# A change to a kernel

A Trainium2 kernel in raw Bass. Each change is traced through the code before it is run; then its result is given, and at the end why.

## The inputs

From the reference program:

~~~python
D_MODEL = 1024
BATCH = 1
SEQ = 128
DEPTH = 2
DEC_BATCH = 1
DEC_SEQ = 512
PAST_LEN = 128
GRID_W = 64
ROPE_BASE = 10000.0
EPS = 1e-6
Q_BLOCK = 128
DA_HEADS = 4
DA_DH = 64
DA_OUT = DA_HEADS * 2 * DA_DH
MLA_HEADS = 8
MLA_Q_RANK = 256
MLA_KV_RANK = 128
MLA_NOPE = 64
MLA_ROPE = 32
MLA_V = 64
MLA_OUT = MLA_HEADS * MLA_V
SWA_HEADS = 8
SWA_KV_HEADS = 2
SWA_DH = 64
WINDOW = 128
W_BLOCK = 128
SWA_OUT = SWA_HEADS * SWA_DH
IN_SIZES = (DA_OUT, DA_OUT, DA_OUT, MLA_Q_RANK, MLA_KV_RANK, MLA_ROPE,
            SWA_HEADS * SWA_DH, SWA_KV_HEADS * SWA_DH, SWA_KV_HEADS * SWA_DH)
IN_COLS = 3 * DA_OUT + MLA_Q_RANK + MLA_KV_RANK + MLA_ROPE + SWA_HEADS * SWA_DH + 2 * SWA_KV_HEADS * SWA_DH
N_EXPERTS = 16
EXPERT_FF = 1024
CAPACITY_FACTOR = 2
kernel_name = 'hybrid_flow_prefix_diffmla_swa_ec'
~~~

The reference program's inputs, by name, type and shape:

~~~text
x_prompt: float32 [1, 128, 1024]
x_sample: float32 [1, 512, 1024]
cache_da_k: float32 [1, 2, 128, 4, 128]
cache_da_v: float32 [1, 2, 128, 4, 128]
cache_mla_ckv: float32 [1, 2, 128, 128]
cache_mla_krope: float32 [1, 2, 128, 32]
cache_swa_k: float32 [1, 2, 128, 2, 64]
cache_swa_v: float32 [1, 2, 128, 2, 64]
c: float32 [1, 1024]
c_ctx: float32 [1024]
w_ada: float32 [2, 1024, 6144]
b_ada: float32 [2, 6144]
norm1: float32 [2, 1024]
norm2: float32 [2, 1024]
w_in: float32 [2, 1024, 2720]
da_lq1: float32 [2, 64]
da_lk1: float32 [2, 64]
da_lq2: float32 [2, 64]
da_lk2: float32 [2, 64]
da_subln: float32 [2, 128]
mla_q_norm: float32 [2, 256]
mla_w_qb: float32 [2, 256, 768]
mla_kv_norm: float32 [2, 128]
mla_w_kvb: float32 [2, 128, 1024]
swa_sink: float32 [2, 8]
w_gate: float32 [2, 1024, 3072]
w_br_da: float32 [2, 512, 1024]
w_br_mla: float32 [2, 512, 1024]
w_br_swa: float32 [2, 512, 1024]
w_o: float32 [2, 1024, 1024]
w_router: float32 [2, 1024, 16]
w_ff1: float32 [2, 16, 1024, 1024]
w_ff3: float32 [2, 16, 1024, 1024]
w_ff2: float32 [2, 16, 1024, 1024]
final_norm: float32 [1024]
~~~

## The kernel

This version passes the check below. Parts that the changes do not touch are left out, as marked.

~~~python
import math
from contextlib import ExitStack
import numpy as np
import concourse.bass as bass
from concourse import mybir
FP32 = mybir.dt.float32
FP32R = mybir.dt.float32r
ALU = mybir.AluOpType
ACT = mybir.ActivationFunctionType
AX = mybir.AxisListType
P = 128
D = 1024
KT = D // P
DEPTH = 2
NLAT, NPR, NCTX = 512, 128, 128
# ... lines 16 to 18 left out
LT = NLAT // P
# ... lines 20 to 34 left out
NE, FF = 16, 1024
CAP_L, CAP_P = 2 * NLAT // NE, 2 * NPR // NE
CAP = CAP_L + CAP_P
PAIRS = NE // 2
SLOTS_P = NE * CAP_P
NEG = -1.0e30
RING = 6
HALF = 4
# ... lines 43 to 117 left out
PAIR_CHUNKS = 2 * 12
# ... lines 119 to 122 left out
def _turns(parts):
    at, out = 0, {}
    for name, n in parts:
        out[name] = at
# ... lines 127 to 133 stand in the diff
    ("mla_heads", MLA_N + 3 * MH), ("mla_out", 16), ("sw_q", 4), ("sw_k", 1), ("sw_rot", 5), ("sw_v", TT),
    ("sw_s", SW_N), ("sw_out", 16), ("o", 8), ("norm2", 1), ("router", 1), ("gather_p", 2),
    ("pairs", 0)])
MM["combine_p"] = _mm_dense + PAIRS * PAIR_MM
# ... lines 138 to 140 left out
TR, _t_dense = _turns([
    ("cols", 1), ("ada", 1), ("da_ctx", 1), ("da_new", 1), ("da", DA_N + TT), ("mla_ctx", 1), ("mla_new", 1),
    ("mla", MLA_N + TT), ("sw_ctx", 1), ("sw_new", 1), ("sw", SW_N + TT), ("h_tok", TT), ("aff", 1),
    ("pos", 1), ("hot_p", 1), ("pairs", 0)])
T_LAYER = _t_dense + PAIRS * PAIR_T
OO, _o_dense = _turns([("da", DA_N), ("mla", MLA_N), ("sw", SW_N), ("pairs", 0)])
# ... lines 147 to 149 left out
AF0, AF1, BF0, BF1, AO, BO = range(6)
UNITS = 2
SPLITS = 4
UK = HALF // UNITS
# ... lines 154 to 160 stand in the diff
    h, t = divmod(i, TT)
    return MM["mla_heads"] + 3 + h * (TT + 3) + t + (3 if t >= 2 and h < MH - 1 else 0)
def mla_prep(h):
# ... lines 164 to 188 left out
def build(nc, a):
    ctx = ExitStack()
    with ctx:
        place = {}
        def sb(name, shape):
            cols_ = int(np.prod(shape[1:]))
            t = nc.alloc_sbuf_tensor_at(name, shape, FP32, offset=arena_at + place["end"])
            place[name] = arena_at + place["end"]
            place["end"] += (cols_ * 4 + 31) // 32 * 32
            assert place["end"] <= ARENA * 4, place["end"]
            return t
        def rounded(name, host, at, shape):
            return nc.alloc_sbuf_tensor_at(name, shape, FP32R, offset=place[host] + 4 * at)
        ARENA = 53184
        arena_at = (nc.sbuf_base + 31) // 32 * 32
        ctx.enter_context(nc.sbuf_tensor("arena", [P, ARENA], FP32))
        place["end"] = 0
        def sem(name):
            return ctx.enter_context(nc.semaphore(name))
        ring = [sb(f"ring{i}", [P, HALF, 512]) for i in range(RING)]
# ... lines 209 to 212 left out
        SCRATCH = 15872
        scratch = sb("scratch", [P, SCRATCH])
        pt = sb("pt", [P, 2, T])
        tmp = [sb(f"tmp{i}", [P, T]) for i in range(3)]
        rstd = tmp_r = sb("rstd", [P, T])
        const = sb("const", [P, CONST_COLS])
        rows = sb("rows", [NROWS, P])
# ... lines 220 to 226 stand in the diff
        ctx_in = sb("ctx_in", [P, 352])
        new_out = sb("new_out", [P, 512])
        stat = sb("stat", [P, 64])
        wr = sb("wr", [P, KT, NE])
        pos_t = sb("pos_t", [P, TT, NE])
        aff = sb("aff", [P, TT, NE])
        def c_(name, rows_=slice(0, P)):
# ... lines 234 to 238 left out
        def view(at, *shape):
            n = int(np.prod(shape))
            assert at + n <= SCRATCH, (at, shape)
            v = scratch[:, at:at + n]
            if len(shape) == 1:
                return v
            if len(shape) == 2:
                return v.rearrange("p (a b) -> p a b", b=shape[1])
            return v.rearrange("p (a b c) -> p a b c", b=shape[1], c=shape[2])
        ident = c_("ident")
        ones = c_("ones")
        da_q, da_k = view(0, 4, T), view(2560, 4, KEYS)
# ... lines 251 to 257 stand in the diff
        ml_k = [view(6400 + i * KEYS, KEYS) for i in range(2)]
        ml_otok = view(7936, TT, 512)
        ml_p = [view(10496 + i * T, T) for i in range(2)]
        ml_o = view(2048, 4, T)
        sw_q, sw_kraw = view(0, 4, T), view(2560, KEYS)
        sw_k = view(3328, 2, KEYS)
# ... lines 264 to 270 stand in the diff
        w_hi = [rounded(f"w_hi{i}", "h", i * UK * 512, [P, UK, 512]) for i in range(SPLITS)]
        x_hi = [rounded("xa_hi", "scratch", 6144, [P, KT, CAP]), rounded("xb_hi", "scratch", 7424, [P, KT, P])]
        x_lo = [rounded("xa_lo", "scratch", 6784, [P, KT, CAP]), rounded("xb_lo", "scratch", 8448, [P, KT, P])]
# ... lines 274 to 284 stand in the diff
        ROWS_OF = (CAP, P)
        LAT_OF = (slice(0, CAP_L), slice(P - CAP_L, P))
        PR_OF = (slice(CAP_L, CAP), slice(0, CAP_P))
        aff_e, work_e, mask_e = view(9472, T), view(10112, T), view(10752, T)
        cum_e = view(11392, T)
        ones_e, top8 = view(12032, T), view(12672, 8)
        mm = [ctx.enter_context(nc.psum_tensor(f"mm{i}", [P, 1024], FP32)) for i in range(2)]
        tp = ctx.enter_context(nc.psum_tensor("tp", [P, 1024], FP32))
        oo = [ctx.enter_context(nc.psum_tensor(f"oo{i}", [P, 512], FP32)) for i in range(2)]
        slot_in = [sem(f"slot{i}_in") for i in range(RING)]
        chunks_free = sem("chunks_free")
        mm_full = [sem(f"mm{i}_full") for i in range(2)]
        mm_empty = [sem(f"mm{i}_empty") for i in range(2)]
        t_full, t_empty = sem("t_full"), sem("t_empty")
        o_full = [sem(f"o{i}_full") for i in range(2)]
        o_empty = [sem(f"o{i}_empty") for i in range(2)]
        const_in, x_in = sem("const_in"), sem("x_in")
        small_in, ctx_kin, ctx_vin, sw_vin, wr_in = (sem("small_in"), sem("ctx_kin"), sem("ctx_vin"),
                                                     sem("sw_vin"), sem("wr_in"))
        small_free, layer_free = sem("small_free"), sem("layer_free")
        cols_ready, silu_e, silu_ready, mod_ready = (sem("cols_ready"), sem("silu_e"), sem("silu_ready"),
                                                     sem("mod_ready"))
        lam_e, lam_e_done = sem("lam_e"), sem("lam_e_done")
        sq_ready, sq_used, var_ready, r0_ready = sem("sq_ready"), sem("sq_used"), sem("var_ready"), sem("r0_ready")
        scaled, h_ready = sem("scaled"), sem("h_ready")
        da_roped, da_kctx_sent, nm_ready, p_mixed = (sem("da_roped"), sem("da_ctx_done"), sem("nm_ready"),
                                                     sem("p_mixed"))
        new_ready, new_sent, v_sent = sem("new_ready"), sem("new_sent"), sem("v_sent")
        ss_ready, o_ready = sem("ss_ready"), sem("o_ready")
        rs_ln, rs_done = sem("rs_ln"), sem("rs_done")
        e_ready, merged_ready = sem("e_ready"), sem("merged_ready")
        c_normed, kr_ready, mq_roped = sem("c_normed"), sem("kr_ready"), sem("mq_roped")
        sw_kready, sw_roped = sem("sw_kready"), sem("sw_roped")
        sink_in, sink_e = sem("sink_in"), sem("sink_e")
        x_ready = sem("x_ready")
        lg_ready, lg_e, aff_ready, pos_ready = sem("lg_ready"), sem("lg_e"), sem("aff_ready"), sem("pos_ready")
        hotp_ready, hot_ready, hotw_ready = sem("hotp_ready"), sem("hot_ready"), sem("hotw_ready")
        xhi_ready, xe_ready = sem("xhi_ready"), sem("xe_ready")
# ... lines 323 to 328 stand in the diff
            n = l * MM_USES[j % 2] + j // 2 + 1
            return n if e is None else n + e * (PAIR_MM // 2)
        def t_count(l, j, e):
# ... lines 332 to 336 left out
        def wait_mm_full(eng, l, j, e=None):
            eng.wait_ge(mm_full[j % 2], mm_count(l, j, e))
        def wait_mm_empty(eng, l, j, e=None):
            eng.wait_ge(mm_empty[j % 2], mm_count(l, j, e))
        def wait_mm_read(eng, l, j, e=None):
            eng.wait_ge(mm_empty[j % 2], mm_count(l, j, e) + 1)
        def wait_t_full(eng, l, j, e=None):
            eng.wait_ge(t_full, t_count(l, j, e))
        def wait_t_empty(eng, l, j, e=None):
            eng.wait_ge(t_empty, t_count(l, j, e))
        def wait_t_read(eng, l, j, e=None):
            eng.wait_ge(t_empty, t_count(l, j, e) + 1)
        def wait_o_full(eng, l, j, e=None):
            eng.wait_ge(o_full[j % 2], o_count(l, j, e))
        def wait_o_empty(eng, l, j, e=None):
            eng.wait_ge(o_empty[j % 2], o_count(l, j, e))
        def chunk_use(l, i, e=None):
# ... lines 354 to 359 stand in the diff
            sp.dma_start(const[:, :], a["const"]).then_inc(const_in, 16)
            sp.dma_start(tok[:, 0:LT, :], a["x_sample"][0].rearrange("(t p) c -> p t c", p=P)).then_inc(x_in, 16)
            sp.dma_start(tok[:, PRT, :], a["x_prompt"][0]).then_inc(x_in, 16)
# ... lines 363 to 378 left out
            with sp.Fori(0, DEPTH) as l:
# ... lines 380 to 414 left out
                with sp.Fori(0, PAIRS) as e:
# ... lines 416 to 418 left out
                    for half, blocks in ((0, hidden), (1, hidden), (0, out), (1, out)):
                        for w, c0 in blocks:
                            for k0 in (0, HALF):
                                sp.wait_ge(chunks_free, l * LAYER_CHUNKS + e * PAIR_CHUNKS + (i + 1))
                                sp.dma_start(ring[i % RING][:, :, :],
                                             a[w][l, 2 * e + half, k0 * P:(k0 + HALF) * P, c0:c0 + 512]
                                             .rearrange("(k p) c -> p k c", p=P)).then_inc(slot_in[i % RING], 16)
                                i += 1
            sp.wait_ge(y_ready, 2)
            sp.dma_start(a["y_sample"][0].rearrange("(t p) c -> p t c", p=P), tok[:, 0:LT, :]).then_inc(y_sent, 16)
            sp.dma_start(a["y_prompt"][0], tok[:, PRT, :]).then_inc(y_sent, 16)
            sp.wait_ge(y_sent, 32)
            sp.wait_ge(new_sent, DEPTH * NEW_STORES * 16)
            sp.wait_ge(v_sent, DEPTH * 2 * 16)
        @block.gpsimd
# ... lines 434 to 448 stand in the diff
                consumed(MM["da_out"] + 7, 3)
                consumed(MM["da_out"] + 15, 3)
                consumed(MM["mla_in"] + 3, 2)
                consumed(mla_prep(MH - 1) + 2, 2)
# ... lines 453 to 455 left out
                consumed(MM["sw_v"] + TT - 1, 2)
                consumed(MM["sw_out"] + 7, 3)
                consumed(MM["sw_out"] + 15, 3)
                consumed(MM["o"] + 3, 2)
# ... lines 460 to 466 stand in the diff
            pe.wait_ge(const_in, 16)
            pe.wait_ge(x_in, 32)
            for t in range(TT):
                pe.wait_ge(t_empty, t + 1)
                for k in range(KT):
                    last = pe.transpose(tp[:, k * P:(k + 1) * P], tok[:, t, k * P:(k + 1) * P], ident)
                last.then_inc(t_full, 1)
# ... lines 474 to 479 left out
            def norm_sum(l, turn, sq0, used0, tiles):
                wait_mm_empty(pe, l, turn)
# ... lines 482 to 487 left out
            def wait_chunks(l, i, n, e=None):
                for c in range(i, i + n):
                    pe.wait_ge(slot_in[c % RING], 16 * chunk_use(l, c, e))
            def weight(i, k, c0, c1):
                return ring[(i + k // HALF) % RING][:, k % HALF, c0:c1]
            def branch_out(l, chunk, turn, o_t):
                for m in range(KT):
# ... lines 495 to 497 left out
                    m0 = (m % 4) * P
# ... lines 499 to 535 left out
            def turn_outputs(l, j, o_tok, ready, n):
# ... lines 537 to 540 left out
                last.then_inc(t_full, 1)
# ... lines 542 to 551 left out
            with pe.Fori(0, DEPTH) as l:
                pe.wait_ge(small_in, l * SMALL_LOADS * 16 + SMALL_LOADS * 16)
                wait_t_empty(pe, l, TR["cols"])
                pe.transpose(tp[:, 0:NROWS], rows[:, :], ident[0:NROWS, 0:NROWS]).then_inc(t_full, 1)
# ... lines 556 to 567 stand in the diff
                pe.sem_inc(pe_waited, 1)
                for m in range(48):
                    last = pe.transpose(tp[:, 2 * m:2 * m + 2], ada_row[0:2, m * P:(m + 1) * P], ident[0:2, 0:2])
                last.then_inc(t_full, 1)
                norm_sum(l, MM["norm1"], 0, 0, KT)
                pe.wait_ge(ctx_kin, l * 64 + 64)
                wait_t_empty(pe, l, TR["da_ctx"])
                for m in range(4):
                    last = pe.transpose(tp[:, m * P:(m + 1) * P], da_ctx[:, m * P:(m + 1) * P], ident)
                last.then_inc(t_full, 1)
                pe.wait_ge(h_ready, l * 2 + 1)
                c = FIRST["in"]
                for name, cc in (("da_q", c), ("da_k", c + 2)):
                    wait_chunks(l, cc, 2)
                    for m in range(4):
                        j = MM[name] + m
                        wait_mm_empty(pe, l, j)
                        product(mm[j % 2], lambda k: weight(cc, k, m * P, (m + 1) * P), lambda k: h[:, k, :], KT)\
                            .then_inc(mm_full[j % 2], 1)
# ... lines 587 to 808 left out
                for g in range(2):
# ... lines 810 to 815 left out
                    last.then_inc(mm_full[j % 2], 1)
# ... lines 817 to 820 left out
                last.then_inc(t_full, 1)
                def gather(turn, g, e, of):
                    if g == 0:
                        pe.wait_ge(hot_ready, l * PAIRS + of + 1)
                    wait_mm_empty(pe, l, turn, e)
                    for k in range(4):
                        for t in range(LT):
                            last = pe.matmul(mm[turn % 2][:, k * P:(k + 1) * P],
                                             tok[:, t, (4 * g + k) * P:(4 * g + k + 1) * P],
# ... lines 830 to 843 stand in the diff
                    j = job_turn(q, last_pair)
                    out = mm[j % 2]
# ... lines 846 to 852 stand in the diff
                            for i, (a_, b_) in enumerate(((hi, w_lo), (lo, w_hi), (hi, w_hi))):
                                last = pe.matmul(out[0:rows_, bank:bank + 512], a_[:, k, 0:rows_],
# ... lines 855 to 860 stand in the diff
                    pe.wait_ge(hid_ready, (l * PAIRS + e) * 4 + (q + 1))
                    wait_t_empty(pe, l, turn, e)
                    for k in range(4):
# ... lines 864 to 875 stand in the diff
                    job(BF1, e, last_pair)
                    wait_t_read(pe, l, t0 + 1, e)
                    job(AO, e, last_pair)
                    turn_hidden(BF0, t0 + 2, e)
                    if not last_pair:
                        gather(m0 + G0, 0, e, e + 1)
                    turn_hidden(BF1, t0 + 3, e)
                    if not last_pair:
# ... lines 884 to 907 stand in the diff
                for k in range(KT):
                    for g in range(2):
                        last = pe.matmul(mm[j % 2][:, k * P:(k + 1) * P], ye_ptok[:, g, k * P:(k + 1) * P],
                                         hotw_pt[:, g, :], start=(g == 0), stop=(g == 1))
                last.then_inc(mm_full[j % 2], 1)
            norm_sum(DEPTH, 0, 0, 0, KT)
            pe.wait_ge(h_ready, DEPTH * 2 + 1)
            for t in range(TT):
# ... lines 916 to 918 left out
                last.then_inc(t_full, 1)
        @block.scalar
        def _(act):
            def copy(out, in_, scale=1.0):
                return act.activation(out, in_, ACT.Copy, scale=scale)
# ... lines 924 to 939 left out
            def gates(l, turn):
                for m in range(KT):
# ... lines 942 to 945 left out
                    act.activation(tmp[m % 2][:, :], mm[j % 2][:, 0:T], ACT.Exp, scale=-1.0).then_inc(mm_empty[j % 2], 1)
            def exps(l, i0, i, j, out, width, sum_at):
                act.wait_ge(nm_ready, l * NM_LAYER + (i0 + i + 1))
                wait_mm_full(act, l, j)
                act.activation(out, mm[j % 2][:, 0:width], ACT.Exp, bias=stat[:, sum_at:sum_at + 1],
                               accum_out=stat[:, sum_at + 16:sum_at + 17])
            with act.Fori(0, DEPTH) as l:
                act.wait_ge(cols_ready, l + 1)
                lo, hi = ROWS["c"][0], ROWS["c_ctx"][1]
# ... lines 955 to 961 stand in the diff
                act.wait_ge(x_ready, l * 2 + 1)
                squares(l, KT, 0, 0, lambda k: x[:, k, :])
                first_rstd(l, 0)
                shifts(l, 0, 0)
                wait_t_full(act, l, TR["da_ctx"])
                copy(da_k[:, :, NLAT:T], tp[:, 0:512].rearrange("p (m t) -> p m t", m=4)).then_inc(t_empty, 1)
                for m in range(4):
                    j = MM["da_q"] + m
                    wait_mm_full(act, l, j)
                    copy(da_q[:, m, :], mm[j % 2][:, 0:T], DH ** -0.5).then_inc(mm_empty[j % 2], 1)
                for m in range(4):
# ... lines 973 to 975 left out
                    copy(da_k[:, m, T:KEYS], mm[j % 2][:, NLAT:T]).then_inc(mm_empty[j % 2], 1)
                for t in range(TT):
                    j = MM["da_v"] + t
                    wait_mm_full(act, l, j)
                    copy(da_v[:, t if t < LT else PRT + 1, :], mm[j % 2][:, 0:512]).then_inc(mm_empty[j % 2], 1)
# ... lines 981 to 993 left out
                def keep_squares(i):
                    o = OO["da"] + i
                    wait_o_full(act, l, o)
                    act.activation(rstd[:, 0:P], oo[o % 2][:, 0:P], ACT.Square,
                                   accum_out=stat[:, 32 + i % 8:33 + i % 8])
# ... lines 999 to 1136 left out
                for t in range(TT):
                    wait_t_full(act, l, TR["h_tok"] + t)
                    copy(tok[:, t, :], tp[:, :]).then_inc(t_empty, 1)
                for g in range(2):
                    j = MM["gather_p"] + g
                    wait_mm_full(act, l, j)
                    copy(xe_p[:, 4 * g:4 * g + 4, :],
                         mm[j % 2][:, :].rearrange("p (k s) -> p k s", k=4)).then_inc(mm_empty[j % 2], 1)
                wait_t_full(act, l, TR["hot_p"])
                copy(hotw_pt.rearrange("p g s -> p (g s)"), tp[:, 0:2 * P]).then_inc(t_empty, 1)
                def hi_of_chunk(n, e, last_pair=False):
                    i = N_DENSE + n
                    for u in range(UNITS):
                        m = UNITS * n + u
                        p = m - SPLITS
                        if p >= 0:
# ... lines 1153 to 1159 stand in the diff
                            .then_inc(w_hi_ready, 1)
                def hi_of_tokens(turn, g, e):
                    wait_mm_full(act, l, turn, e)
                    v = mm[turn % 2][:, 0:512].rearrange("p (k s) -> p k s", k=4)
                    copy(x_hi[0][:, 4 * g:4 * g + 4, LAT_OF[0]], v[:, :, 0:CAP_L])
                    copy(x_hi[1][:, 4 * g:4 * g + 4, LAT_OF[1]], v[:, :, CAP_L:]).then_inc(xhi_ready, 1)
# ... lines 1166 to 1170 left out
                def silu(q, e, last_pair):
                    j = job_turn(q, last_pair)
                    rows_ = ROWS_OF[q // 2]
# ... lines 1174 to 1176 left out
                def hi_of_hidden(q, turn, e):
                    rows_ = ROWS_OF[q // 2]
                    n = q % 2
                    wait_t_full(act, l, turn, e)
                    copy(hid_hi[:, 4 * n:4 * n + 4, 0:rows_],
                         tp[:, 0:512].rearrange("p (k s) -> p k s", k=4)[:, :, 0:rows_]).then_inc(hid_hi_ready, 1)
                def outputs(q, e, last_pair):
                    half = q - AO
                    j = job_turn(q, last_pair)
                    wait_mm_full(act, l, j, e)
# ... lines 1187 to 1208 stand in the diff
                        if n == 17:
                            silu(BF1, e, last_pair)
                        if n == 21:
                            outputs(AO, e, last_pair)
                            hi_of_hidden(BF0, t0 + 2, e)
                            if not last_pair:
                                hi_of_tokens(m0 + G0, 0, e)
                            hi_of_hidden(BF1, t0 + 3, e)
# ... lines 1217 to 1234 stand in the diff
                act.wait_ge(ye_stored, 32 * PAIRS * l + (32 * PAIRS + 32))
                act.dma_start(ye_ptok, a["ye_pr"].rearrange("e s c -> (e s) c").rearrange("(g p) c -> p g c", p=P))\
                    .then_inc(ye_back, 16)
# ... lines 1238 to 1240 left out
            for t in range(TT):
                wait_t_full(act, DEPTH, t)
                copy(tok[:, t, :], tp[:, :]).then_inc(t_empty, 1)
            act.drain()
            act.sem_inc(y_ready, 2)
        @block.vector
        def _(dve):
            def tt(out, in0, in1, op):
                return dve.tensor_tensor(out, in0, in1, op)
            def ts(out, in0, s1, op0, s2=None, op1=None):
                if op1 is None:
                    return dve.tensor_scalar(out, in0, s1, None, op0)
                return dve.tensor_scalar(out, in0, s1, s2, op0, op1)
            def stt(out, in0, s, in1, op0, op1):
                return dve.scalar_tensor_tensor(out=out, in0=in0, scalar=s, in1=in1, op0=op0, op1=op1)
# ... lines 1256 to 1304 left out
            def turn_probs(l, j, i, n):
                wait_t_full(dve, l, j)
                dve.tensor_copy(pt[:, i % 2, 0:n * P], tp[:, 0:n * P]).then_inc(t_empty, 1)
            for t in range(TT):
                dve.wait_ge(t_full, t + 1)
                dve.tensor_copy(x[:, :, t * P:(t + 1) * P],
                                tp[:, :].rearrange("p (k t) -> p k t", k=KT)).then_inc(t_empty, 1)
            dve.memset(ctx_in[:, :], 0.0)
            dve.drain()
            dve.sem_inc(x_ready, 1)
            dve.sem_inc(layer_free, 1)
            with dve.Fori(0, DEPTH) as l:
                wait_t_full(dve, l, TR["cols"])
                dve.tensor_copy(cols[:, :], tp[:, 0:NROWS])
                dve.drain()
                dve.sem_inc(t_empty, 1)
                dve.sem_inc(cols_ready, 1)
                dve.wait_ge(silu_e, l + 1)
                ts(silu_t[:, :], silu_t[:, :], 1.0, ALU.add)
                dve.drain()
                dve.reciprocal(silu_t[:, :], silu_t[:, :])
# ... lines 1326 to 1333 stand in the diff
                dve.tensor_reduce(lam[:, 0:2], bc[:, 0:4 * DH].rearrange("p (g d) -> p g d", g=2)[:, :, 0:DH],
                                  AX.X, ALU.add).then_inc(lam_e, 1)
                dve.wait_ge(lam_e_done, l + 1)
                tt(lam[:, 4:5], lam[:, 3:4], lam[:, 2:3], ALU.subtract)
# ... lines 1338 to 1343 stand in the diff
                   cols[:, b0:b0 + 48].unsqueeze(2).to_broadcast([P, 48, 2]), ALU.add).then_inc(t_empty, 1)
                dve.drain()
                for n, name in enumerate(("norm1", "norm2")):
# ... lines 1347 to 1554 left out
                def f(v):
                    return v.bitcast(FP32)
                def select(of):
                    for half in range(2):
                        last = tt(hot[:, :, half, :], c_("iota").unsqueeze(1).to_broadcast([P, LT, CAP_L]),
                                  pos_t[:, 0:LT, bass.ds(2 * of + half, 1)].to_broadcast([P, LT, CAP_L]),
                                  ALU.is_equal)
                    last.then_inc(hot_ready, 1)
                def weigh(of):
                    for half in range(2):
# ... lines 1565 to 1577 stand in the diff
                    for half in range(2):
                        cs = LAT_OF[half]
                        last = tt(x_lo[half][:, 4 * g:4 * g + 4, cs], v[:, :, half * CAP_L:(half + 1) * CAP_L],
                                  f(x_hi[half][:, 4 * g:4 * g + 4, cs]), ALU.subtract)
                    last.then_inc(mm_empty[turn % 2], 1)
                def lo_of_prompt(of):
                    dve.wait_ge(xhi_ready, (l * PAIRS + of) * 3 + 3)
# ... lines 1585 to 1589 left out
                    dve.sem_inc(xe_ready, 1)
                def hidden(q, e, last_pair):
                    j = job_turn(q, last_pair)
                    rows_ = ROWS_OF[q // 2]
                    n = q % 2
                    dve.wait_ge(silu_out, (l * PAIRS + e) * 4 + (q + 1))
                    tt(hid[0:rows_, n * 512:(n + 1) * 512], mm[j % 2][0:rows_, 512:1024], tmp[n][0:rows_, 0:512],
                       ALU.mult).then_inc(mm_empty[j % 2], 1)
                    dve.drain()
                    dve.sem_inc(hid_ready, 1)
                def lo_of_hidden(q, e):
                    rows_ = ROWS_OF[q // 2]
                    n = q % 2
                    dve.wait_ge(hid_hi_ready, (l * PAIRS + e) * 4 + (q + 1))
# ... lines 1604 to 1628 stand in the diff
                            lo_of_hidden(BF1, e)
# ... lines 1630 to 1641 stand in the diff
                lo_of_chunk(0, 0)
                lo_of_chunk(1, 0)
# ... lines 1644 to 1652 stand in the diff
                    stt(x[:, k, NLAT:T], mm[j % 2][:, k * P:(k + 1) * P], mod[:, 40 + k, 1:2], x[:, k, NLAT:T],
                        ALU.mult, ALU.add)
                dve.drain()
                for s in (mm_empty[j % 2], x_ready, small_free, layer_free):
                    dve.sem_inc(s, 1)
# ... lines 1658 to 1687 left out
~~~

## The check

Each version is built for the chip and then run in the instruction-level simulator with its race detector on. The run must end, and the outputs must be finite and agree with the reference within bounds. A version can fail by a data race, a semaphore race, a deadlock, NaN or inf, wrong values, a read of memory that it has not written, or a refusal by the build. The simulator fills memory that was never written with NaN and refuses most reads of bytes that still belong to an earlier tile. The race detector takes semaphore waits and drains, with what follows from them, as order. Queue order serves between TensorE's matmuls and transposes, except in the row-tile case below; on another engine it does not order a compute instruction's write after an earlier compute instruction's read, whatever the distance. It also counts as data races, when nothing orders them, two engines on one PSUM bank and 32-partition quadrant, reads included; two matmuls from different row tiles of one tiling mode into one bank and quadrant; and two Pool instructions in which different Q7 cores both read or both write the same 16 partitions, the cores being counted from each operand's start partition. A wait on an engine's compute instruction covers its earlier compute instructions. Most reads of SBUF or PSUM bytes last written under another tensor's name are refused, padding included.

## Change 1, to the kernel above

~~~diff
--- before.py
+++ after.py
@@ -127,7 +127,7 @@
         at += n
     return out, at
 DA_N, SW_N, MLA_N = TT * DA_H, TT * SW_H, TT * MH
-PAIR_MM, PAIR_T, PAIR_O = 8, 5, 8
+PAIR_MM, PAIR_T, PAIR_O = 8, 4, 8
 MM, _mm_dense = _turns([
     ("ada", 12), ("norm1", 1), ("da_q", 4), ("da_k", 4), ("da_rot", 8), ("da_v", TT), ("da_s", 2 * DA_N),
     ("da_out", 16), ("mla_in", 4), ("mla_norm", 2), ("kr_rot", 1), ("mla_v", KEY_TILES),
@@ -154,7 +154,12 @@
 PAIR_UNITS = PAIR_CHUNKS * UNITS
 JOB_UNITS = 4 * UNITS
 USED_PAIR = PAIR_UNITS - 6
+ADA_JOB = 2 * UNITS
+ADA_UNITS = 12 * ADA_JOB
+LAYER_UNITS = ADA_UNITS + PAIRS * PAIR_UNITS
+LAYER_USED = ADA_UNITS - 12 + PAIRS * USED_PAIR
 G0, G1 = 5, 6
+COMBINE_AT = JOB_UNITS // 2
 def job_turn(q, last):
     return MM["pairs"] + 2 + (q if q < BO else (5 if last else 7))
 def mla_s(i):
@@ -220,7 +225,9 @@
         cols = sb("cols", [P, NROWS])
         mod = sb("mod", [P, 48, 2])
         gain = sb("gain", [P, 2, KT, 2])
-        silu_c = sb("silu_c", [P, KT, 2])
+        sb("silu_c", [P, 2, KT, 2])
+        c_hi = nc.alloc_sbuf_tensor_at("c_hi", [P, KT, 2], FP32R, offset=place["silu_c"])
+        c_lo = nc.alloc_sbuf_tensor_at("c_lo", [P, KT, 2], FP32R, offset=place["silu_c"] + 8 * KT)
         silu_t = sb("silu_t", [P, 2 * KT])
         bc = sb("bc", [P, 4 * DH + SW_H + 2])
         lam = sb("lam", [P, 8])
@@ -251,7 +258,7 @@
         da_v = view(5632, KEY_TILES, 512)
         da_o = view(8704, 2, 512)
         da_p = [[view(9728 + (2 * i + m) * T, T) for m in range(2)] for i in range(2)]
-        da_ctx = view(9728, 512)
+        da_ctx = view(0, 512)
         cq, ckv = view(0, 2, T), view(1280, KEYS)
         ml_v = view(2048, KEY_TILES, 512)
         ml_q = [view(5120 + i * T, T) for i in range(2)]
@@ -264,7 +271,7 @@
         sw_v = view(4864, KEY_TILES, SW_KV * DH)
         sw_o = view(5632, 2, 512)
         sw_p = [view(6656 + i * 512, 512) for i in range(2)]
-        ada_row = view(0, 6 * D)
+        ada_row = view(9728, 6 * D)
         xe_p = view(0, KT, SLOTS_P)
         ye_ptok = view(0, 2, D)
         w_lo = [rounded(f"w_lo{i}", "scratch", 2048 + i * UK * 512, [P, UK, 512]) for i in range(SPLITS)]
@@ -274,11 +281,13 @@
         hid = view(9472, FF)
         hid_hi = rounded("hid_hi", "h", 2 * CHUNK, [P, KT, P])
         hid_lo = rounded("hid_lo", "scratch", 10496, [P, KT, P])
-        ye = view(11520, D)
+        ye_hi = rounded("ye_hi", "scratch", 11520, [P, D])
+        ye_lo = rounded("ye_lo", "tmp0", 0, [P, D])
         ye_pr = view(12544, D)
         hot = view(13568, LT, 2, CAP_L)
         hotw = view(14080, LT, 2, CAP_L)
-        hotw_t = view(14592, NLAT)
+        hot_t = rounded("hot_t", "scratch", 14592, [P, NLAT])
+        aff_slot = stat[:, 63:64]
         hot_p = view(15104, NE, CAP_P)
         hotw_p = view(15360, NE, CAP_P)
         hotw_pt = view(15616, 2, P)
@@ -323,6 +332,7 @@
         w_hi_ready, w_ready, w_used = sem("w_hi_ready"), sem("w_ready"), sem("w_used")
         silu_out, hid_ready, hid_hi_ready = sem("silu_out"), sem("hid_ready"), sem("hid_hi_ready")
         ye_stored, ye_back, ye_done = sem("ye_stored"), sem("ye_back"), sem("ye_done")
+        ye_hi_ready, aff_slot_ready = sem("ye_hi_ready"), sem("aff_slot_ready")
         y_ready, y_sent = sem("y_ready"), sem("y_sent")
         pe_waited = sem("pe_waited")
         def mm_count(l, j, e):
@@ -354,6 +364,14 @@
             before = LAYER_CHUNKS // RING + (1 if i % RING < LAYER_CHUNKS % RING else 0)
             n = l * before + i // RING + 1
             return n if e is None else n + e * (PAIR_CHUNKS // RING)
+        def pair_part(l, e, m):
+            return l * LAYER_UNITS + e * PAIR_UNITS + (ADA_UNITS + m + 1)
+        def pair_used(l, e, p):
+            return l * LAYER_USED + e * USED_PAIR + (ADA_UNITS - 12 + p - p // JOB_UNITS + 1)
+        def ada_part(l, m):
+            return l * LAYER_UNITS + (m + 1)
+        def ada_used(l, p):
+            return l * LAYER_USED + (p - p // ADA_JOB + 1)
         block = ctx.enter_context(nc.Block())
         @block.sync
         def _(sp):
@@ -434,15 +452,16 @@
         def _(pool):
             pool.sem_inc(chunks_free, RING)
             pool.sem_inc(small_free, 1)
-            for s in (*mm_empty, t_empty, *o_empty, w_used):
+            for s in (*mm_empty, t_empty, *o_empty):
                 pool.sem_inc(s, 1)
             pool.sem_inc(ye_stored, 32)
             with pool.Fori(0, DEPTH) as l:
                 def consumed(turn, n, e=None):
                     wait_mm_full(pool, l, turn, e)
                     pool.sem_inc(chunks_free, n)
-                for b in range(12):
-                    consumed(MM["ada"] + b, 2)
+                for n in range(24):
+                    pool.wait_ge(w_ready, ada_part(l, n * UNITS + UNITS - 1))
+                    pool.sem_inc(chunks_free, 1)
                 consumed(MM["da_q"] + 3, 2)
                 consumed(MM["da_k"] + 3, 2)
                 consumed(MM["da_v"] + TT - 1, 2)
@@ -460,7 +479,7 @@
                 consumed(MM["o"] + 7, 2)
                 with pool.Fori(0, PAIRS) as e:
                     for n in range(PAIR_CHUNKS):
-                        pool.wait_ge(w_ready, (l * PAIRS + e) * PAIR_UNITS + (n + 1) * UNITS)
+                        pool.wait_ge(w_ready, pair_part(l, e, n * UNITS + UNITS - 1))
                         pool.sem_inc(chunks_free, 1)
         @block.tensor
         def _(pe):
@@ -556,12 +575,16 @@
                 pe.wait_ge(silu_ready, l + 1)
                 for b in range(12):
                     j = MM["ada"] + b
-                    wait_chunks(l, 2 * b, 2)
                     wait_mm_empty(pe, l, j)
-                    for k in range(KT):
-                        last = pe.matmul(mm[j % 2][0:2, 0:512], silu_c[:, k, :], weight(2 * b, k, 0, 512),
-                                         start=(k == 0), stop=(k == KT - 1))
-                    last.then_inc(mm_full[j % 2], 1)
+                    for c in range(ADA_JOB):
+                        m = ADA_JOB * b + c
+                        pe.wait_ge(w_ready, ada_part(l, m))
+                        for kk in range(UK):
+                            k = c * UK + kk
+                            for i, (a_, b_) in enumerate(((c_hi, w_lo), (c_lo, w_hi), (c_hi, w_hi))):
+                                last = pe.matmul(mm[j % 2][0:2, 0:512], a_[:, k, :], b_[m % SPLITS][:, kk, :],
+                                                 start=(k == 0 and i == 0), stop=(k == KT - 1 and i == 2))
+                        last.then_inc(mm_full[j % 2] if c == ADA_JOB - 1 else w_used, 1)
                 wait_mm_read(pe, l, MM["ada"] + 10)
                 wait_mm_read(pe, l, MM["ada"] + 11)
                 wait_t_empty(pe, l, TR["ada"])
@@ -830,14 +853,16 @@
                                              hot[:, t, :, :].rearrange("p a s -> p (a s)"),
                                              start=(t == 0), stop=(t == LT - 1))
                     last.then_inc(mm_full[turn % 2], 1)
-                def turn_hot(turn, e, of):
-                    pe.wait_ge(hotw_ready, l * PAIRS + of + 1)
-                    wait_t_empty(pe, l, turn, e)
-                    for t in range(LT):
-                        last = pe.transpose(tp[:, t * P:(t + 1) * P], hotw[:, t, :, :].rearrange("p a s -> p (a s)"),
-                                            ident)
-                    last.then_inc(t_full, 1)
-                def job(q, e, last_pair):
+                def combine(k, of):
+                    if k == 0:
+                        pe.wait_ge(ye_done, l * PAIRS + of + 1)
+                    j = OO["pairs"] + k
+                    wait_o_empty(pe, l, j, of)
+                    for i, y in enumerate((ye_lo, ye_hi)):
+                        last = pe.matmul(oo[j % 2][:, :], y[:, k * P:(k + 1) * P], hot_t[:, :],
+                                         start=(i == 0), stop=(i == 1))
+                    last.then_inc(o_full[j % 2], 1)
+                def job(q, e, last_pair, before=None):
                     half = q % 2 if q >= AO else q // 2
                     rows_ = ROWS_OF[half]
                     hi, lo = (hid_hi, hid_lo) if q >= AO else (x_hi[half], x_lo[half])
@@ -846,7 +871,7 @@
                     wait_mm_empty(pe, l, j, e)
                     for c in range(JOB_UNITS):
                         n = JOB_UNITS * q + c
-                        pe.wait_ge(w_ready, (l * PAIRS + e) * PAIR_UNITS + (n + 1))
+                        pe.wait_ge(w_ready, pair_part(l, e, n))
                         bank = (c // (2 * UNITS)) * 512
                         for kk in range(UK):
                             k = (c % (2 * UNITS)) * UK + kk
@@ -855,6 +880,8 @@
                                                  b_[n % SPLITS][:, kk, :], start=(k == 0 and i == 0),
                                                  stop=(k == KT - 1 and i == 2))
                         last.then_inc(mm_full[j % 2] if c == JOB_UNITS - 1 else w_used, 1)
+                        if before is not None and COMBINE_AT <= n < COMBINE_AT + KT:
+                            combine(n - COMBINE_AT, before)
                 def turn_hidden(q, turn, e):
                     half, n = q // 2, q % 2
                     rows_ = ROWS_OF[half]
@@ -864,12 +891,17 @@
                         last = pe.transpose(tp[:, k * P:k * P + rows_],
                                             hid[0:rows_, (4 * n + k) * P:(4 * n + k + 1) * P],
                                             ident[0:rows_, 0:rows_])
+                    if q == AF0:
+                        pe.wait_ge(hotw_ready, l * PAIRS + e + 1)
+                        for t in range(LT):
+                            last = pe.transpose(tp[:, (LT + t) * P:(LT + t + 1) * P],
+                                                hotw[:, t, :, :].rearrange("p a s -> p (a s)"), ident)
                     last.then_inc(t_full, 1)
-                def pair(e, last_pair=False):
-                    m0, t0 = MM["pairs"] + 2, TR["pairs"] + 1
+                def pair(e, before=None, last_pair=False):
+                    m0, t0 = MM["pairs"] + 2, TR["pairs"]
                     pe.wait_ge(xe_ready, l * PAIRS + e + 1)
-                    job(AF0, e, last_pair)
-                    job(AF1, e, last_pair)
+                    job(AF0, e, last_pair, before)
+                    job(AF1, e, last_pair, before)
                     turn_hidden(AF0, t0, e)
                     job(BF0, e, last_pair)
                     turn_hidden(AF1, t0 + 1, e)
@@ -884,24 +916,14 @@
                         gather(m0 + G1, 1, e, e + 1)
                     wait_t_read(pe, l, t0 + 3, e)
                     job(BO, e, last_pair)
-                    pe.wait_ge(ye_done, l * PAIRS + e + 1)
-                    if last_pair:
-                        wait_t_read(pe, l, TR["pairs"] + 5, e - 1)
-                    for k in range(KT):
-                        j = OO["pairs"] + k
-                        wait_o_empty(pe, l, j, e)
-                        pe.matmul(oo[j % 2][:, :], ye[:, k * P:(k + 1) * P], hotw_t, start=True, stop=True)\
-                            .then_inc(o_full[j % 2], 1)
-                    if not last_pair:
-                        turn_hot(t0 + 4, e, e + 1)
                 gather(MM["pairs"], 0, None, 0)
                 gather(MM["pairs"] + 1, 1, None, 0)
-                turn_hot(TR["pairs"], None, 0)
-                wait_t_read(pe, l, TR["pairs"])
-                pe.sem_inc(pe_waited, 1)
-                with pe.Fori(0, PAIRS - 1) as e:
-                    pair(e)
-                pair(PAIRS - 1, True)
+                pair(0)
+                with pe.Fori(1, PAIRS - 1) as e:
+                    pair(e, e - 1)
+                pair(PAIRS - 1, PAIRS - 2, True)
+                for k in range(KT):
+                    combine(k, PAIRS - 1)
                 pe.wait_ge(ye_back, l * 16 + 16)
                 j = MM["combine_p"]
                 wait_mm_empty(pe, l, j)
@@ -955,7 +977,23 @@
                 act.activation(silu_t[:, :], cols[:, lo:hi], ACT.Exp, scale=-1.0).then_inc(silu_e, 1)
                 act.wait_ge(lam_e, l + 1)
                 act.activation(lam[:, 2:4], lam[:, 0:2], ACT.Exp).then_inc(lam_e_done, 1)
+                def hi_of_ada(b):
+                    for m in range(ADA_JOB * b, ADA_JOB * (b + 1)):
+                        p = m - SPLITS
+                        if p >= 0:
+                            if p % ADA_JOB == ADA_JOB - 1:
+                                wait_mm_full(act, l, MM["ada"] + p // ADA_JOB)
+                            else:
+                                act.wait_ge(w_used, ada_used(l, p))
+                        i, u = divmod(m, UNITS)
+                        if u == 0:
+                            act.wait_ge(slot_in[i % RING], 16 * chunk_use(l, i))
+                        copy(w_hi[m % SPLITS][:, :, :], ring[i % RING][:, u * UK:(u + 1) * UK, :])\
+                            .then_inc(w_hi_ready, 1)
+                hi_of_ada(0)
                 for b in range(12):
+                    if b < 11:
+                        hi_of_ada(b + 1)
                     j = MM["ada"] + b
                     wait_mm_full(act, l, j)
                     copy(ada_row[0:2, b * 512:(b + 1) * 512], mm[j % 2][0:2, 0:512]).then_inc(mm_empty[j % 2], 1)
@@ -1153,7 +1191,7 @@
                             if p % JOB_UNITS == JOB_UNITS - 1:
                                 wait_mm_full(act, l, job_turn(p // JOB_UNITS, last_pair), e)
                             else:
-                                act.wait_ge(w_used, (l * PAIRS + e) * USED_PAIR + (p - p // JOB_UNITS + 2))
+                                act.wait_ge(w_used, pair_used(l, e, p))
                         if u == 0:
                             act.wait_ge(slot_in[i % RING], 16 * chunk_use(l, i, e))
                         copy(w_hi[m % SPLITS][:, :, :], ring[i % RING][:, u * UK:(u + 1) * UK, :])\
@@ -1187,22 +1225,21 @@
                     if half == 0:
                         act.wait_ge(ye_stored, 32 * (l * PAIRS + e) + 32)
                     copy(ye_pr[PR_OF[half], :], mm[j % 2][PR_OF[half], :])
-                    copy(ye[LAT_OF[half], :], mm[j % 2][LAT_OF[half], :]).then_inc(mm_empty[j % 2], 1)
+                    copy(ye_hi[LAT_OF[half], :], mm[j % 2][LAT_OF[half], :], aff_slot[LAT_OF[half], :])\
+                        .then_inc(ye_hi_ready, 1)
                     act.drain()
-                    if half == 1:
-                        act.sem_inc(ye_done, 1)
                     act.dma_start(a["ye_pr"][2 * e + half], ye_pr[PR_OF[half], :]).then_inc(ye_stored, 16)
                 def pair(e, last_pair=False):
-                    m0, t0 = MM["pairs"] + 2, TR["pairs"] + 1
+                    m0, t0 = MM["pairs"] + 2, TR["pairs"]
                     for n in range(2, PAIR_CHUNKS if last_pair else PAIR_CHUNKS + 2):
-                        if n == PAIR_CHUNKS + 1:
-                            outputs(BO, e, last_pair)
                         hi_of_chunk(n, e, last_pair)
                         if n == 5:
                             silu(AF0, e, last_pair)
                         if n == 9:
                             silu(AF1, e, last_pair)
                             hi_of_hidden(AF0, t0, e)
+                            act.activation(hotw[:, :, :, :].rearrange("p t a s -> p (t a s)"), tp[:, NLAT:2 * NLAT],
+                                           ACT.Copy, accum_out=aff_slot).then_inc(aff_slot_ready, 1)
                         if n == 13:
                             silu(BF0, e, last_pair)
                             hi_of_hidden(AF1, t0 + 1, e)
@@ -1217,18 +1254,12 @@
                             if not last_pair:
                                 hi_of_tokens(m0 + G1, 1, e)
                                 hi_of_prompt(e + 1)
-                    if last_pair:
-                        outputs(BO, e, last_pair)
-                    else:
-                        wait_t_full(act, l, t0 + 4, e)
-                        copy(hotw_t, tp[:, 0:NLAT]).then_inc(t_empty, 1)
+                    outputs(BO, e, last_pair)
                 hi_of_chunk(0, 0)
                 hi_of_chunk(1, 0)
                 hi_of_tokens(MM["pairs"], 0, None)
                 hi_of_tokens(MM["pairs"] + 1, 1, None)
                 hi_of_prompt(0)
-                wait_t_full(act, l, TR["pairs"])
-                copy(hotw_t, tp[:, 0:NLAT]).then_inc(t_empty, 1)
                 with act.Fori(0, PAIRS - 1) as e:
                     pair(e)
                 pair(PAIRS - 1, True)
@@ -1326,8 +1357,12 @@
                 dve.drain()
                 for g, name in enumerate(("c", "c_ctx")):
                     lo, hi = ROWS[name]
-                    last = tt(silu_c[:, :, g], silu_t[:, g * KT:(g + 1) * KT], cols[:, lo:hi], ALU.mult)
-                last.then_inc(silu_ready, 1)
+                    tt(silu_t[:, g * KT:(g + 1) * KT], silu_t[:, g * KT:(g + 1) * KT], cols[:, lo:hi], ALU.mult)
+                dve.drain()
+                silu_v = silu_t[:, :].rearrange("p (g k) -> p k g", g=2)
+                dve.tensor_copy(c_hi[:, :, :], silu_v)
+                dve.drain()
+                tt(c_lo[:, :, :], silu_v, c_hi[:, :, :].bitcast(FP32), ALU.subtract).then_inc(silu_ready, 1)
                 tt(bc[:, 0:DH], bc[:, 0:DH], bc[:, DH:2 * DH], ALU.mult)
                 tt(bc[:, 2 * DH:3 * DH], bc[:, 2 * DH:3 * DH], bc[:, 3 * DH:4 * DH], ALU.mult)
                 dve.drain()
@@ -1338,6 +1373,11 @@
                 dve.drain()
                 tt(lam[:, 5:6], lam[:, 4:5], bc[:, 4 * DH + SW_H:4 * DH + SW_H + 1], ALU.subtract)
                 tt(lam[:, 7:8], col("subln"), bc[:, 4 * DH + SW_H + 1:4 * DH + SW_H + 2], ALU.mult)
+                for m in range(ADA_UNITS):
+                    i, u = divmod(m, UNITS)
+                    dve.wait_ge(w_hi_ready, ada_part(l, m))
+                    tt(w_lo[m % SPLITS][:, :, :], ring[i % RING][:, u * UK:(u + 1) * UK, :],
+                       w_hi[m % SPLITS][:, :, :].bitcast(FP32), ALU.subtract).then_inc(w_ready, 1)
                 b0 = ROWS["b_ada"][0]
                 wait_t_full(dve, l, TR["ada"])
                 tt(mod[:, :, :], tp[:, 0:96].rearrange("p (m g) -> p m g", g=2),
@@ -1565,13 +1605,30 @@
                         last = tt(hotw[:, :, half, :], hot[:, :, half, :],
                                   aff[:, 0:LT, bass.ds(2 * of + half, 1)].to_broadcast([P, LT, CAP_L]), ALU.mult)
                     last.then_inc(hotw_ready, 1)
-                def lo_of_chunk(n, e):
+                def spread(k, of):
+                    j = OO["pairs"] + k
+                    wait_o_full(dve, l, j, of)
+                    stt(x[:, k, 0:NLAT], oo[j % 2][:, :], mod[:, 40 + k, 0:1], x[:, k, 0:NLAT], ALU.mult, ALU.add)\
+                        .then_inc(o_empty[j % 2], 1)
+                def outputs(q, e, last_pair):
+                    half = q - AO
+                    j = job_turn(q, last_pair)
+                    rows_ = LAT_OF[half]
+                    dve.wait_ge(ye_hi_ready, (l * PAIRS + e) * 2 + (half + 1))
+                    stt(ye_lo[rows_, :], mm[j % 2][rows_, :], aff_slot[rows_, :], f(ye_hi[rows_, :]),
+                        ALU.mult, ALU.subtract).then_inc(mm_empty[j % 2], 1)
+                    if half == 1:
+                        dve.drain()
+                        dve.sem_inc(ye_done, 1)
+                def lo_of_chunk(n, e, before=None):
                     i = N_DENSE + n
                     for u in range(UNITS):
                         m = UNITS * n + u
-                        dve.wait_ge(w_hi_ready, (l * PAIRS + e) * PAIR_UNITS + (m + 1))
+                        dve.wait_ge(w_hi_ready, pair_part(l, e, m))
                         tt(w_lo[m % SPLITS][:, :, :], ring[i % RING][:, u * UK:(u + 1) * UK, :],
                            f(w_hi[m % SPLITS][:, :, :]), ALU.subtract).then_inc(w_ready, 1)
+                        if before is not None and 0 <= m - SPLITS - COMBINE_AT < KT:
+                            spread(m - SPLITS - COMBINE_AT, before)
                 def lo_of_tokens(turn, g, e, of):
                     dve.wait_ge(xhi_ready, (l * PAIRS + of) * 3 + (g + 1))
                     v = mm[turn % 2][:, 0:512].rearrange("p (k s) -> p k s", k=4)
@@ -1604,25 +1661,28 @@
                     tt(hid_lo[:, 4 * n:4 * n + 4, 0:rows_],
                        tp[:, 0:512].rearrange("p (k s) -> p k s", k=4)[:, :, 0:rows_],
                        f(hid_hi[:, 4 * n:4 * n + 4, 0:rows_]), ALU.subtract).then_inc(t_empty, 1)
-                def pair(e, last_pair=False):
-                    m0, t0 = MM["pairs"] + 2, TR["pairs"] + 1
+                def pair(e, before=None, last_pair=False):
+                    m0, t0 = MM["pairs"] + 2, TR["pairs"]
                     for n in range(2, PAIR_CHUNKS if last_pair else PAIR_CHUNKS + 2):
-                        lo_of_chunk(n, e)
-                        if n == 3 and not last_pair:
-                            select(e + 1)
-                            dve.drain()
-                            weigh(e + 1)
+                        lo_of_chunk(n, e, before)
                         if n == 5:
                             hidden(AF0, e, last_pair)
                         if n == 9:
                             hidden(AF1, e, last_pair)
+                            dve.wait_ge(aff_slot_ready, l * PAIRS + e + 1)
+                            ts(hot_t[:, :], tp[:, NLAT:2 * NLAT], 0.0, ALU.is_gt)
                             lo_of_hidden(AF0, e)
+                            if not last_pair:
+                                select(e + 1)
+                                dve.drain()
+                                weigh(e + 1)
                         if n == 13:
                             hidden(BF0, e, last_pair)
                             lo_of_hidden(AF1, e)
                         if n == 17:
                             hidden(BF1, e, last_pair)
                         if n == 21:
+                            outputs(AO, e, last_pair)
                             lo_of_hidden(BF0, e)
                             if not last_pair:
                                 lo_of_tokens(m0 + G0, 0, e, e + 1)
@@ -1630,12 +1690,7 @@
                             if not last_pair:
                                 lo_of_tokens(m0 + G1, 1, e, e + 1)
                                 lo_of_prompt(e + 1)
-                    for k in range(KT):
-                        j = OO["pairs"] + k
-                        wait_o_full(dve, l, j, e)
-                        stt(x[:, k, 0:NLAT], oo[j % 2][:, :], mod[:, 40 + k, 0:1], x[:, k, 0:NLAT], ALU.mult, ALU.add)\
-                            .then_inc(o_empty[j % 2], 1)
-                    dve.drain()
+                    outputs(BO, e, last_pair)
                 select(0)
                 dve.drain()
                 weigh(0)
@@ -1644,9 +1699,13 @@
                 lo_of_tokens(MM["pairs"], 0, None, 0)
                 lo_of_tokens(MM["pairs"] + 1, 1, None, 0)
                 lo_of_prompt(0)
-                with dve.Fori(0, PAIRS - 1) as e:
-                    pair(e)
-                pair(PAIRS - 1, True)
+                pair(0)
+                with dve.Fori(1, PAIRS - 1) as e:
+                    pair(e, e - 1)
+                pair(PAIRS - 1, PAIRS - 2, True)
+                for k in range(KT):
+                    spread(k, PAIRS - 1)
+                dve.drain()
                 j = MM["combine_p"]
                 wait_mm_full(dve, l, j)
                 for k in range(KT):
~~~

### Trace

**1. The diff, hunk by hunk.**
- PAIR_T goes from 5 to 4, so the separate `turn_hot` turn on `tp` disappears.
- New constants: ADA_JOB = 4, ADA_UNITS = 48, LAYER_UNITS = 48 + 8·48 = 432, LAYER_USED = 36 + 8·42 = 372, COMBINE_AT = 8 // 2 = 4.
- `silu_c` is split into FP32R `c_hi` and `c_lo`.
- `da_ctx` moves from scratch 9728 to 0; `ada_row` moves from 0 to 9728..15872.
- `ye` becomes `ye_hi` (scratch 11520) and `ye_lo` (host `tmp0`, 1024 columns). `hotw_t` becomes `hot_t`. `aff_slot` is `stat[:, 63:64]`.
- New semaphores `ye_hi_ready` and `aff_slot_ready`; new helpers `pair_part`, `pair_used`, `ada_part`, `ada_used`.
- Pool: no initial increment of `w_used`; ada chunks are freed on `w_ready`.
- PE: ada runs as three products; `combine` is threaded into jobs AF0 and AF1 of the following pair; the hot transposes ride on turn AF0.
- ACT: `hi_of_ada`, scaled `ye_hi`, an accumulated `aff_slot`, and `outputs(BO)` moved to the end of the pair.
- DVE: the `c_hi`/`c_lo` split, low parts of ada, `spread`, `outputs`, `hot_t`, and a later `select`/`weigh`.

**2. `w_used` and `w_ready` counts.** Ada raises `w_used` on 3 units of 4, so 36 times, equal to ADA_UNITS − 12. In a pair 7 of 8 units raise it, so 42, equal to USED_PAIR. `pair_used(0,0,0)` = 36 + 0 − 0 + 1 = 37, the first increment in pair 0. p=6 gives 43, p=8 gives 44, p=46 gives 78 = 36 + 42. For ada, p=0 gives 1, p=2 gives 3, p=4 gives 4. The removed initial increment matches the change from +2 to +1.

**3. Can ada deadlock?** `hi_of_ada(0)` fills the four slots with no wait on PE. `hi_of_ada(1)` waits for p=0,1,2 through `w_used` 1, 2, 3 and for p=3 through `mm_full` of turn 0. Of `w_ready`, PE job 0 needs only 1..4. DVE reaches its ada loop after `lam_e_done`, which ACT raises before `hi_of_ada(0)`. The last trip b=11 skips the prefetch. `hi_of_ada(b+1)` waits on PE only for job b, not for job b+1, so ACT may prefetch before reading job b. The order closes.

**4. Do the ada buffers clash in scratch?** `w_lo` takes 2048..6144 (UK = 2, four of 1024). `ada_row` takes 9728..15872, ending exactly at SCRATCH. `da_ctx` takes 0..512. No two overlap. `da_q` (0..2560) overwrites `da_ctx` only after ACT has waited for the `da_ctx` transposes through `wait_t_full(act, l, TR["da_ctx"])`. The gate on the `da_ctx` load is left out, so nothing is concluded from it.

**5. The hot transposes.** `turn_hidden(AF0)` writes `tp` 0:512 (bank 0) and 512:1024 (bank 1). ACT reads bank 1 and raises `aff_slot_ready`; DVE waits for it before `ts(hot_t...)`. `t_empty` rises at `lo_of_hidden`, later on DVE. ACT's dump into `hotw` follows the transposes by `t_full`, and `weigh(e + 1)` follows `aff_slot_ready`. `hot_t` is rewritten after `hidden(AF1)`, whose `silu_out` needs `mm_full` of unit 15; combine(7) was issued after unit 11. That one is ordered.

**6. Is every byte of `ye_hi` and `ye_lo` written before `combine`?** CAP_L = 64, so LAT_OF is 0:64 and 64:128, which together cover all partitions. `ye_done` rises after the DVE drain in the second half. Coverage is complete.

**7. Where does `ye_lo` lie?** `tmp0` is [P, T] with T = 640, so 2560 bytes, a multiple of 32; `tmp1` starts at column 640. `ye_lo` therefore covers all of `tmp0` and columns 0..384 of `tmp1`. In the pair, `hidden(q)` reads `tmp[n][0:rows_, 0:512]` with n = q % 2 after `silu_out`; the silu result for AF0 therefore lies in `tmp[0][0:80, 0:512]`, the same bytes as `ye_lo[0:80, 0:512]`. Those columns feed combine(0) to combine(3).

**8. Does `silu(AF0)` of pair 1 come after combine(3) of pair 0?** PE in job AF0, q = 0: units n = 4, 5, 6, 7 are followed by combine(0), (1), (2), (3). The lines are `last.then_inc(mm_full[j % 2] if c == JOB_UNITS - 1 else w_used, 1)` and only then `combine(n - COMBINE_AT, before)`. So `mm_full` rises on unit 7's last matmul, before combine(3). The increment covers combine(0..2), not combine(3), which reads `ye_lo[:, 384:512]`.

**9. Does another ACT wait cover combine(3)?** ACT runs `hi_of_chunk(5)` before `silu(AF0)`. Its unit 10 waits `pair_used` for p=6; its unit 11 has p=7 and waits `mm_full` of AF0. Its `slot_in` waits lead back to DMA and chunk release by `w_ready`, which belong to earlier chunks. The next point that would cover combine(3) is a `w_used` from job AF1 (p=8, at unit 12, chunk 6), after the silu. Combine(3) raises `o_full`, awaited only by DVE's `spread(3)` at m = 11; ACT has no wait on that. The silu body is partly left out, but it is unchanged and comes from code in which `tmp` had no reader on PE in this phase; no printed wait of ACT before it covers combine(3).

Combine(3) may also be held at `wait_o_empty` until `spread(1)`, which sits after unit 9 on DVE, so the delay is real. The ACT write and PE read stay unordered on `tmp0` columns 384:512, partitions 0..79.

**10. The other half of the overlap.** `silu(AF1)` writes `tmp[1]`, bytes of combine(5..7). Its `mm_full` is at unit 15, after combine(7) at unit 11. Ordered. `outputs(AO)` writes `ye_lo` after `hidden(BF1)` and its drain on DVE. Ordered as well.

**11. Weighing.** The unordered pair appears first in layer 0, pair 1, and recurs in each pair that carries a `before`. No earlier refusal or deadlock shows in the printed lines. If timing let the write land first, the read would meet bytes under the name `tmp0` or wrong values; but the missing order holds on every schedule. The forecast is a data race between ACT's silu write to `tmp[0]` and PE's combine(3) read of `ye_lo`.

Verdict before the run: it fails with a data race (chance of passing: 7 in 100).

### Result

The version failed with a data race.

~~~text
RaceCondition: Single-core race (core 0)
WRITE(tmp0_60) without proper synchronization with prior op READ(ye_lo_96) which is PE instruction #3156, but this WRITE is only synchronized with PE instructions through #3155.
Prior Instruction I-6600 :  PE Matmult wait:S[o1_empty]>=R[PE_tmp_6585] out=[dt.float32@oo1_set:[[512, 128], [1, 512]]] in=[dt.float32r@hot_t_97_set:[[512, 128], [1, 512]], dt.float32r@ye_lo_96_set+384:[[1024, 128], [1, 128]]] start_tensor_calc=True stop_tensor_calc=False tile_size=(128, 128) tile_position=(0, 0) 
Current Instruction I-10268 : ACT Activation wait:S[mm0_full]>=R[Activation_tmp_10263] out=[dt.float32@tmp0_60_set:[[640, 80], [1, 512]]] in=[dt.float32@mm0_set:[[1024, 80], [1, 512]], 0, 1, 0] func=ActivationFunctionType.Silu  update:S[silu_out]++1
~~~

## Trying a fix

Step 8 found this fault: READ(ye_lo_96) at +384, PE instruction #3156, is combine(3), while ACT's Silu into tmp0_60 waits only for mm0_full, which covers #3155. The repair must issue combine(3) before unit 7's increment; COMBINE_AT moves the reads and their spreads together.

~~~diff
--- before.py
+++ after.py
@@ -160,5 +160,5 @@
 LAYER_USED = ADA_UNITS - 12 + PAIRS * USED_PAIR
 G0, G1 = 5, 6
-COMBINE_AT = JOB_UNITS // 2
+COMBINE_AT = JOB_UNITS // 4
 def job_turn(q, last):
     return MM["pairs"] + 2 + (q if q < BO else (5 if last else 7))
~~~

Combines 0 to 4, all that read tmp0's bytes, now precede unit 7's mm_full; combine(7), after unit 9, precedes AF1's. The risk is a deadlock: combine(k) follows unit k + 2 and needs spread(k - 2), after DVE's unit k + 4, whose high part waits for unit k. That increment precedes combine(k), so the loop stays open. A hidden race in unprinted lines remains possible. Chance of passing: 88 in 100.

The patched version passed the check.

The run confirms that issuing `combine(3)` before unit 7's increment removes the reported race, and it met no deadlock; the patched version was not run on a chip. The patch cures the fault. PE now waits for `ye_done` after unit 2 instead of after unit 4. Moving the combines is not the only repair, as the try's "must" would have it: an ACT wait before the Silu that covers `combine(3)`, or a `ye_lo` apart from the bytes of `tmp`, would also remove this race. A value of 3 would, by the printed lines, also suffice: the Silu leaves columns 512 to 639, which `combine(4)` reads, alone.

## Why change 1 failed

The deciding rule is the message's and that of the Trainium skill's architecture overview: engines run in parallel and synchronize only through semaphores. A wait on the increment of a PE compute instruction covers that instruction and the earlier compute instructions, never a later one. Before the change `ye` lay in `scratch`, so no combine read the bytes of `tmp`. A chip has the same unordered write and read and could combine overwritten values; how often is not run.

The trace in hindsight. Steps 8 and 9 decided it and hold. The Silu body is partly left out, so steps 7 and 9 inferred its write; the message confirms the buffer, its extent and the wait. T = 640 was also inferred and fits the printed row step. Step 4's gate on the `da_ctx` load stayed open and remains unprinted. Step 10's AF1 half is ordered in the failing version and in the patched version.

To carry over. When a new buffer is laid over a tile that another engine still writes, check that a wait before that write, directly or through a chain of waits, covers the last read of each shared byte, down to the single instruction at the boundary.
